# A change to a kernel

A Trainium2 kernel in raw Bass. Each change is traced through the code before it is run; then its result is given, and at the end why.

## The inputs

From the reference program:

~~~python
D_MODEL = 1024
BATCH = 1
SEQ = 2048
DEPTH = 1
HEAD_DIM = 64
MIX_WIDTH = D_MODEL
A_WIDTH = MIX_WIDTH // 4
A_HEADS = A_WIDTH // HEAD_DIM
CHUNK = 128
B_WIDTH = MIX_WIDTH // 2
B_HEADS = B_WIDTH // HEAD_DIM
B_KV_HEADS = B_HEADS // 4
KV_WIDTH = B_KV_HEADS * HEAD_DIM
WINDOW = 128
BLOCK = WINDOW
N_BUCKETS = 32
MAX_DISTANCE = 128
C_WIDTH = MIX_WIDTH - A_WIDTH - B_WIDTH
CONV_WIDTH = 31
IN_WIDTH = 2 * A_WIDTH + B_WIDTH + 2 * KV_WIDTH + 2 * C_WIDTH
N_EXPERTS = 32
N_GROUPS = 4
EXPERTS_PER_GROUP = N_EXPERTS // N_GROUPS
TOP_K = 2
D_EXPERT = D_MODEL // 2
MOE_BLOCK = 128
ALPHA = (2 * DEPTH) ** 0.25
BETA = (8 * DEPTH) ** -0.25
LN_EPS = 1e-5
ADA_SCALE = 0.2
NEG_INF = -1e30
kernel_name = 'hybrid_gmlp_swa_conformer_grouped_moe_encoder'
_drawn_inputs = setup_inputs
def setup_inputs(seed: int = 0) -> dict:
    key = jax.random.key(seed)
    ks = iter(jax.random.split(key, 40))
    def nrm(shape, s=1.0):
        return s * jax.random.normal(next(ks), shape, jnp.float32)
    L = DEPTH
    return {
        'x': nrm((BATCH, SEQ, D_MODEL)),
        'c': nrm((BATCH, D_MODEL)),
        'ada_w': nrm((L, D_MODEL, 6 * D_MODEL), ADA_SCALE * D_MODEL ** -0.5),
        'ada_b': nrm((L, 6 * D_MODEL), 0.02),
        'w_in': nrm((L, D_MODEL, IN_WIDTH), D_MODEL ** -0.5),
        'b_in': nrm((L, IN_WIDTH), 0.02),
        'gmlp_ln_g': 1.0 + nrm((L, A_WIDTH), 0.02),
        'gmlp_ln_b': nrm((L, A_WIDTH), 0.02),
        'gmlp_ws': nrm((L, A_HEADS, CHUNK, CHUNK), CHUNK ** -0.5),
        'gmlp_bs': 1.0 + nrm((L, A_HEADS, CHUNK), 0.02),
        'attn_sink': nrm((L, B_HEADS), 0.5),
        'conv_w': nrm((L, CONV_WIDTH, C_WIDTH), CONV_WIDTH ** -0.5),
        'conv_b': nrm((L, C_WIDTH), 0.02),
        'conv_ln_g': 1.0 + nrm((L, C_WIDTH), 0.02),
        'conv_ln_b': nrm((L, C_WIDTH), 0.02),
        'w_out': nrm((L, MIX_WIDTH, D_MODEL), BETA * MIX_WIDTH ** -0.5),
        'b_out': nrm((L, D_MODEL), 0.02),
        'ln_mix_g': 1.0 + nrm((L, D_MODEL), 0.02),
        'ln_mix_b': nrm((L, D_MODEL), 0.02),
        'w_gate': nrm((L, N_EXPERTS, D_MODEL, D_EXPERT), D_MODEL ** -0.5),
        'w_up': nrm((L, N_EXPERTS, D_MODEL, D_EXPERT), D_MODEL ** -0.5),
        'w_down': nrm((L, N_EXPERTS, D_EXPERT, D_MODEL), BETA * D_EXPERT ** -0.5),
        'ln_ffn_g': 1.0 + nrm((L, D_MODEL), 0.02),
        'ln_ffn_b': nrm((L, D_MODEL), 0.02),
        'rel_bias': nrm((N_BUCKETS, B_HEADS), 0.5),
        'router_w': nrm((D_MODEL, N_EXPERTS), D_MODEL ** -0.5),
        'router_bias': nrm((N_EXPERTS,), 0.01),
    }
def setup_inputs(seed=0):
    import zlib
    import numpy as np
    out = dict(_drawn_inputs(seed))
    spreads = {}
    factors = {'gmlp_ln_g': 3.631,
     'gmlp_ln_b': 4.599,
     'gmlp_bs': 3.406,
     'attn_sink': 8.0,
     'conv_ln_g': 3.731,
     'conv_ln_b': 6.593,
     'ln_ffn_g': 2.827,
     'ln_ffn_b': 2.91}
    for name, (base, spread) in spreads.items():
        noise = np.random.default_rng([zlib.crc32(name.encode()), seed]).standard_normal(out[name].shape)
        drawn = base * np.exp(spread * noise) if base else spread * noise
        out[name] = __import__('jax').numpy.asarray(drawn.astype(out[name].dtype))
    for name, factor in factors.items():
        out[name] = (out[name] * factor).astype(out[name].dtype)
    return out
~~~

## The kernel

This version passes the check below. Parts that the changes do not touch are left out, as marked.

~~~python
import math
from contextlib import ExitStack
import numpy as np
import concourse.bass as bass
from concourse import mybir
ALU = mybir.AluOpType
ACT = mybir.ActivationFunctionType
AX = mybir.AxisListType
F32 = mybir.dt.float32
F32R = mybir.dt.float32r
I32 = mybir.dt.int32
P = 128
D = 1024
SEQ = 2048
TILES = SEQ // P
DC = D // P
HD = 64
A_W, A_HEADS = 256, 4
B_W, B_HEADS, KV_HEADS = 512, 8, 2
C_W, TAPS = 256, 31
# ... lines 21 to 30 left out
E, GROUPS, EPG = 32, 4, 8
# ... lines 32 to 36 left out
HALF = 512
ROWS = 32
QUARTERS = P // ROWS
QUARTER = D // QUARTERS
# ... lines 41 to 47 left out
PAD_TILES = 2
RING = 4
# ... lines 50 to 57 left out
CONST = {}
# ... lines 59 to 84 left out
    turn = expert_turns()
# ... lines 86 to 125 left out
def wait_apart(engine, met, *waits):
    waits = [(sem, value if isinstance(value, int) else engine.to_reg(value)) for sem, value in waits]
    if any(not isinstance(value, int) for _, value in waits):
        engine.wait_ge(*met)
    for sem, value in waits:
        engine.wait_ge(sem, value)
def row_of(ap, t):
    return ap[bass.ds(t, 1)].rearrange("a p n -> (a p) n")
GATE, VALUE, SGU_V, SGU_U, KEY, VAL, QUERY = range(7)
# ... lines 135 to 142 left out
EDGE = 32
# ... lines 144 to 146 left out
LN_WINDOWS = (((0, 512), (512, 496)), ((0, 352), (352, 344), (696, 344)))
# ... lines 148 to 174 left out
def project_tokens(nc, io, keep):
    with ExitStack() as ctx:
        def sb(name, shape, dt=F32):
            return ctx.enter_context(nc.sbuf_tensor(name, shape, dt))
        def sem(name):
            keep["done_semaphores"].append(nc.alloc_semaphore(name=name))
            return keep["done_semaphores"][-1]
        const = keep["const"]
        C = {k: const[:, a:b] for k, (a, b) in CONST.items()}
# ... lines 184 to 232 left out
        banks = [ctx.enter_context(nc.psum_tensor(f"proj_bank{b}", [P, HALF], F32)) for b in range(8)]
# ... lines 234 to 239 left out
        late_landed = [sem(f"ada_late_landed_{i}") for i in range(2)]
# ... lines 241 to 295 left out
        def _(sp):
# ... lines 297 to 349 left out
            def store_q(n):
                h, p, m, side = unit_of(n)
                at = units_up_to(n, (QUERY,)) - 1
# ... lines 353 to 433 left out
        def _(pe):
# ... lines 435 to 473 left out
            def shift_bias():
                pe.wait_ge(params_landed, 16 * N_PARAMS)
                for c in range(2):
                    for hh in range(2):
                        rows, head = slice(HD * hh, HD * hh + HD), 2 * c + hh
# ... lines 479 to 507 left out
            def transpose_sgu(macro):
# ... lines 509 to 516 left out
                for i in range(4):
                    for c in range(2):
                        at = (i % 2) * A_W + c * P
# ... lines 520 to 588 left out
        def _(dve):
            tt, ts, stt, copy = (nc.vector.tensor_tensor, nc.vector.tensor_scalar, nc.vector.scalar_tensor_tensor,
# ... lines 591 to 687 left out
            def gate_sgu(macro):
# ... lines 689 to 698 left out
                for c in range(2):
                    index = ya_index(macro, c)
# ... lines 701 to 703 left out
            def centre(h):
                for w in range(len(LN_WINDOWS[h])):
                    n, at = LN_WINDOWS[h][w][1], windows_before(h, w)
                    dve.wait_ge(mean_filled, at + 1)
                    tt(conv[:, :, conv_cols(h, w)], conv[:, :, conv_cols(h, w)],
                       banks[LN_BANKS[w]][:, 0:n].unsqueeze(1).to_broadcast([P, CC, n]), ALU.subtract
                       ).then_inc(cen_ready, 1)
            def invert(h, windows):
                for w in windows:
                    n, at = LN_WINDOWS[h][w][1], windows_before(h, w)
# ... lines 714 to 726 left out
            def split_yc(h, windows):
                for w in windows:
                    n = LN_WINDOWS[h][w][1]
                    for c in range(CC):
                        index = yc_index(h, w, c)
# ... lines 732 to 734 left out
            for h in range(2):
                taps = convolve(h)
                for r in range(PER_HALF):
                    n = PER_HALF * h + r
                    _, p, m, side = unit_of(n)
                    macro, kind, bank = 2 * h + m, kind_of(n), banks[bank_of(n)]
# ... lines 741 to 744 left out
                    bias = b_in[:, chunk:chunk + 1]
                    if kind == VALUE:
# ... lines 747 to 752 left out
                        at = EDGE + HALF * m
# ... lines 754 to 788 left out
                    if h == 0 and r in (11, 20):
# ... lines 790 to 794 left out
                        rows = slice(0, P // 2) if part == 0 else slice(0, P)
# ... lines 796 to 823 left out
        def _(act):
            af = nc.scalar.activation
# ... lines 826 to 839 left out
            def modulate(macro, k):
                act.wait_ge(x_landed[k // 2], 64 + 16 * (macro - 1))
                af(raw_x(macro, k), raw_x(macro, k), ACT.Identity, bias=mod[:, k:k + 1],
                   scale=mod[:, DC + k:DC + k + 1]).then_inc(x_mod_act, 1)
# ... lines 844 to 847 left out
            for k in range(DC):
                act.wait_ge(mod_ready, k + 1)
                act.wait_ge(x_landed[k % 4], 32 * (k // 4 + 1))
                af(x_raw[:, k, :], x_raw[:, k, :], ACT.Identity, bias=mod[:, k:k + 1],
                   scale=mod[:, DC + k:DC + k + 1]).then_inc(x_mod_act, 1)
# ... lines 853 to 862 left out
            def high_ya(macro):
                for c in range(2):
                    index = ya_index(macro, c)
# ... lines 866 to 869 left out
            def square(h):
                for w in range(len(LN_WINDOWS[h])):
                    act.wait_ge(cen_ready, windows_before(h, w) + 1)
                    af(y_win[:, :, conv_cols(h, w)], conv[:, :, conv_cols(h, w)], ACT.Square).then_inc(sq_ready, 1)
            def root(h):
                for w in range(len(LN_WINDOWS[h])):
                    act.wait_ge(var_filled, windows_before(h, w) + 1)
                    af(std[:, conv_cols(h, w)], banks[LN_BANKS[w]][:, 0:LN_WINDOWS[h][w][1]], ACT.Sqrt,
                       bias=C["eps"]).then_inc(std_ready, 1)
            def silu(h, windows):
                for w in windows:
                    cols, n = conv_cols(h, w), LN_WINDOWS[h][w][1]
                    at = windows_before(h, w)
                    act.wait_ge(norm_ready, at + 1)
                    for c in range(CC):
                        last = af(conv[:, c, cols], conv[:, c, cols], ACT.Silu, bias=cw[:, c, TAPS + 2:TAPS + 3],
                                  scale=cw[:, c, TAPS + 1:TAPS + 2])
                    last.then_inc(silu_ready, 1)
                    act.wait_ge(silu_ready, at + 1)
                    for c in range(CC):
                        index = yc_index(h, w, c)
# ... lines 891 to 893 left out
            def late_silu(w):
                cols, n, at = conv_cols(1, w), LN_WINDOWS[1][w][1], windows_before(1, w)
                act.wait_ge(norm_ready, at + 1)
                for c in range(CC):
                    last = af(conv[:, c, cols], conv[:, c, cols], ACT.Silu, bias=cw[:, c, TAPS + 2:TAPS + 3],
                              scale=cw[:, c, TAPS + 1:TAPS + 2])
# ... lines 900 to 911 left out
            for n in range(UNITS):
# ... lines 913 to 919 left out
                kind, bank, macro = kind_of(n), banks[bank_of(n)], 2 * h + m
                bias = b_in[:, 2 * p + side:2 * p + side + 1]
# ... lines 922 to 950 left out
                elif kind == QUERY:
                    act.wait_ge(q_bias_ready, 1)
                    at = units_up_to(n, (QUERY,)) - 1
# ... lines 954 to 998 left out
        def _(pool):
            ps = nc.gpsimd
            for macro in range(MACROS):
                pool.wait_ge(v_eps_ready, macro + 1)
                ps.tensor_tensor(v_rstd[:, :], v_var[:, :], C["minus_half"].to_broadcast([P, 4]), ALU.pow
                                 ).then_inc(v_rstd_ready, 1)
# ... lines 1005 to 1024 left out
def attend_tokens(nc, io, keep):
    with ExitStack() as ctx:
        def sb(name, shape, dt=F32):
            return ctx.enter_context(nc.sbuf_tensor(name, shape, dt))
        def sem(name):
            return ctx.enter_context(nc.semaphore(name))
        const = keep["const"]
        C = {k: const[:, a:b] for k, (a, b) in CONST.items()}
# ... lines 1033 to 1049 left out
        r, xn, h2, x1 = (sb(n, [P, D]) for n in ("r", "xn", "h2", "x1"))
# ... lines 1051 to 1083 left out
        S = [ctx.enter_context(nc.psum_tensor(f"psum_scores{g}", [P, HALF], F32)) for g in range(2)]
# ... lines 1085 to 1102 left out
        wo_filled, r_ready, eps_ready, rstd_ready, shift_ready, xn_ready, h2_ready, x1_ready = (
# ... lines 1104 to 1113 left out
        spare_steps, spare_cleared = sem("spare_steps"), sem("spare_cleared")
# ... lines 1115 to 1120 left out
        LAST, LAST_PAIR = TILES - 1, TILES // 2 - 1
# ... lines 1122 to 1197 left out
        def _(pe):
# ... lines 1199 to 1210 left out
            def scores(t, i):
# ... lines 1212 to 1217 left out
                for at, (ql, kl) in enumerate(((0, 0), (0, 1), (1, 0))):
                    for g in range(KV_HEADS):
                        rows = slice(HD * g, HD * g + HD)
# ... lines 1221 to 1248 left out
            def weigh(t, chunks):
# ... lines 1250 to 1254 left out
                for c, b in list(enumerate(blocks_of_tile(t)))[chunks.start:chunks.stop]:
                    for g in range(KV_HEADS):
                        rows = slice(HD * g, HD * g + HD)
# ... lines 1258 to 1261 left out
            def transpose_h2(t):
                rows = last_h2 if t == LAST else h2[:, :]
# ... lines 1264 to 1347 left out
        def _(dve):
            tt, ts, stt, copy = (nc.vector.tensor_tensor, nc.vector.tensor_scalar, nc.vector.scalar_tensor_tensor,
# ... lines 1350 to 1558 left out
            def modulate_last():
                dve.wait_ge(pT_filled, B_HEADS * TILES)
                stt(last_h2, r[:, :], r_stat[:, 12:13], h2_gain[:, :], ALU.subtract, ALU.mult).then_inc(h2_steps, 1)
                dve.wait_ge(rstd_ready, TILES)
# ... lines 1563 to 1567 left out
            def keep_last_x1(part):
                if part == 0:
                    stt(last_x1, r[:, :], r_stat[:, 12:13], x1_gain[:, :], ALU.subtract, ALU.mult).then_inc(x1_steps, 1)
                else:
                    dve.wait_ge(x1_steps, TILES)
                    stt(last_x1, last_x1, r_stat[:, 15:16], x1_shift[:, :], ALU.mult, ALU.add).then_inc(x1_ready, 1)
            def block_table():
# ... lines 1575 to 1581 left out
                ts(over, C["block_starts"][0:E, :], counts[:, 0:1], None, ALU.is_lt).then_inc(table_steps, made.one())
# ... lines 1583 to 1585 left out
                ts(n_blocks, n_blocks, 1.0, None, ALU.add).then_inc(n_blocks_ready, 1)
# ... lines 1587 to 1604 left out
                ts(expert, n_ended, float(E - 1), None, ALU.min).then_inc(table_steps, made.one())
                ts(live, n_ended, E - 0.5, None, ALU.is_lt).then_inc(table_steps, made.one())
# ... lines 1607 to 1610 left out
                stt(started, n_passed, 0.5, live, ALU.is_lt, ALU.mult).then_inc(table_steps, made.one())
                stt(column, n_passed, float(E), expert, ALU.mult, ALU.add).then_inc(table_steps, made.one())
                after()
                stt(coming, gu_slot, 4.0, started, ALU.mult, ALU.add).then_inc(table_steps, made.one())
                stt(now, expert, 8.0, started, ALU.mult, ALU.add).then_inc(table_steps, made.one())
                stt(column, column, C["dead_column"], live, ALU.subtract, ALU.mult).then_inc(table_steps, made.one())
                after()
                ts(now, now, 2.0, None, ALU.mult).then_inc(table_steps, made.one())
                ts(list_column[:, :], column, C["dead_column"], None, ALU.add).then_inc(column_ready, 1)
# ... lines 1620 to 1626 left out
            for s in range(TILES + 1):
# ... lines 1628 to 1653 left out
                if s == 2:
                    dve.wait_ge(rows_landed, 64)
                    tt(h2[:, :], x1_shift[:, :], h2_gain[:, :], ALU.mult).then_inc(setup_steps, 1)
                    dve.wait_ge(setup_steps, 3)
                    tt(h2_shift[:, :], h2_shift[:, :], h2[:, :], ALU.add).then_inc(setup_steps, 1)
                    tt(h2_gain[:, :], h2_gain[:, :], x1_gain[:, :], ALU.mult).then_inc(setup_steps, 1)
                    dve.wait_ge(setup_steps, 5)
                    for norm_row in (x1_gain, x1_shift):
                        ts(norm_row[:, :], norm_row[:, :], ALPHA, None, ALU.mult).then_inc(setup_steps, 1)
# ... lines 1663 to 1683 left out
        def _(act):
            af = nc.scalar.activation
# ... lines 1686 to 1693 left out
            def exponentials(t, i):
# ... lines 1695 to 1697 left out
                for g in range(KV_HEADS):
                    h = QPAIRS * g + i
                    act.wait_ge(scores_read, B_HEADS * t + 2 * i + g + 1)
                    af(probs[:, h, 0:n], probs[:, h, 0:n], ACT.Exp, bias=neg_max[:, h:h + 1], scale=-1.0,
                       accum_out=p_sum[:, h:h + 1]).then_inc(exp_ready, 1)
# ... lines 1703 to 1710 left out
            for s in range(STEPS):
# ... lines 1712 to 1717 left out
                if z is not None:
                    act.wait_ge(sink_arg_ready, z + 1)
                    act.wait_ge(exp_ready, B_HEADS * (z + 1))
                    af(sink_exp[:, :], sink_arg[:, :], ACT.Exp).then_inc(sink_exp_ready, 1)
# ... lines 1722 to 1760 left out
        def _(pool):
            ps = nc.gpsimd
# ... lines 1763 to 1765 left out
            ps.memset(spare, 0).then_inc(spare_steps, 1)
            pool.wait_ge(spare_steps, 1)
            for t in range(TILES, TILES + PAD_TILES):
                pool.dma_start(io["x1"][t], x1[:, :]).then_inc(spare_cleared, 16)
                pool.dma_start(io["h2"][t], x1[:, :]).then_inc(spare_cleared, 16)
            pool.wait_ge(spare_cleared, 32 * PAD_TILES)
            ps.tensor_copy(spare.rearrange("p (n k a) -> p n k a", a=2, k=P)[:, :, :, 0],
                           C["pad_rows"].unsqueeze(1).to_broadcast([P, LIST_COLS * ROWS // P // P, P])
                           ).then_inc(spare_steps, 1)
            pool.wait_ge(spare_steps, 2)
            pool.dma_start(io["list_clear"], spare).then_inc(spare_cleared, 16)
            pool.wait_ge(spare_cleared, 32 * PAD_TILES + 16)
            ps.tensor_scalar(spare[0:1, 0:2 * P].rearrange("p (k a) -> p k a", a=2)[:, :, 0], C["pad_rows"][0:1, :],
                             float(QUARTERS * P), None, ALU.add).then_inc(spare_steps, 1)
            pool.wait_ge(spare_steps, 3)
            pool.dma_start(io["list_dead"], spare[0:1, 0:2 * P]).then_inc(spare_cleared, 16)
            pool.wait_ge(spare_cleared, 32 * PAD_TILES + 32)
            for s in range(STEPS):
                out = tile_at(s, 2)
                if out is not None:
                    pool.wait_ge(eps_ready, out + 1)
                    if 0 < out < LAST:
                        pool.wait_ge(xn_ready, out)
                    ps.tensor_tensor(r_stat[:, 15:16], r_stat[:, 14:15], C["minus_half"], ALU.pow
                                     ).then_inc(rstd_ready, 1)
                if (u := pair_at(s, 7)) is not None:
                    if u >= 2:
                        pool.wait_ge(ids_scattered[u % 2], 64 * (u // 2))
                    ps.tensor_copy(entry[:, u % 2, :, :, 0], C["token_rows"][:, 2 * u:2 * u + 2].unsqueeze(2
                                   ).to_broadcast([P, 2, 2])).then_inc(token_ready, 1)
                    pool.wait_ge(token_ready, u + 1)
                    pool.wait_ge(addr_ready, u + 1)
                    pool.wait_ge(route_kept, u + 1)
                    for i in range(2):
                        for choice in range(2):
# ... lines 1801 to 1806 stand in the diff
        def sb(name, shape, dt=F32):
            return ctx.enter_context(nc.sbuf_tensor(name, shape, dt))
        return {
            "gate_up_now": sb("gate_up_now", [P, DC, 2 * DE]),
            "down_now": sb("down_now", [P, EC, D]),
            "gate_up_raw": sb("gate_up_raw", [P, GU_SLOTS, DC, 2 * DE]),
            "down_raw": sb("down_raw", [P, DOWN_SLOTS, EC, D]),
# ... lines 1814 to 1816 left out
def run_experts(nc, io, keep):
    with ExitStack() as ctx:
        def sb(name, shape, dt=F32):
            return ctx.enter_context(nc.sbuf_tensor(name, shape, dt))
        def sem(name):
            return ctx.enter_context(nc.semaphore(name))
        const = keep["const"]
        C = {k: const[:, a:b] for k, (a, b) in CONST.items()}
# ... lines 1825 to 1827 left out
        down_raw, down_now = tiles["down_raw"], tiles["down_now"]
        reserved = sb("expert_tiles_reserved", [P, keep["expert_width"]])
        x_rows, x_now = sb("x_rows", [P, RING, QUARTER]), sb("x_now", [P, QUARTER])
        xT = sb("xT", [P, DC, ROWS])
        gate_silu, hidden = sb("gate_silu", [P, P]), sb("hidden", [P, P])
        hT = sb("hT", [P, EC, ROWS])
        y_rows, gain2 = sb("y_rows", [P, RING, QUARTER]), sb("gain2", [P, QUARTER])
        first_list, first_index = sb("first_list", [P, 2], I32), sb("first_index", [P, 1], I32)
        block_lists = [sb(f"block_lists_{i}", [P, ROWS, 2], I32) for i in range(2)]
        list_column, table = C["list_column"].bitcast(I32), keep["table"]
        rows_apart, weights_apart = sb("rows_apart", [P, 2, QUARTERS, ROWS]), sb("weights_apart", [P, 2, QUARTERS, ROWS])
# ... lines 1839 to 1846 stand in the diff
        lists_landed, ids_scattered = [sem(f"block_lists_landed_{i}") for i in range(2)], keep["ids_scattered"]
# ... lines 1848 to 1854 stand in the diff
            sem("sum_ready"), sem("mean_ready"), sem("squares_ready"), sem("var_ready"), sem("rstd_ready"),
            sem("centred"), sem("out_ready"))
        gu_landed, down_landed = keep["gate_up_landed"], keep["down_landed"]
        gu_by_act, gu_by_dve = sem("gu_copied_by_act"), sem("gu_copied_by_dve")
        down_by_act, down_by_dve = sem("down_copied_by_act"), sem("down_copied_by_dve")
        gu_freed, down_freed = sem("gu_raw_freed"), sem("down_raw_freed")
        row_index_ready, add_index_ready = sem("row_index_ready"), sem("add_index_ready")
        x_gathered = [sem(f"x_gathered_{i}") for i in range(RING)]
# ... lines 1863 to 1867 left out
        y_added = [sem(f"y_added_{i}") for i in range(RING)]
        def table_value(engine, row, j, low, high):
            return engine.value_load(table[0:1, row, bass.ds(j, 1)], min_val=low, max_val=high)
        def raw_chunk(raw, slot, k):
            return raw[:, bass.ds(slot, 1), k, :].rearrange("p a b -> p (a b)")
        def blocks(engine, but=0):
            return table_value(engine, N_ALL, but, BLOCKS_MIN - but, BLOCKS_MAX - but)
        def parts_of(word):
            next_first, first = word & 1, (word >> 1) & 1
            return next_first, first, word >> 4, ((word >> 2) & 3).with_bounds(min_val=0, max_val=GU_SLOTS - 1)
        def in_ring(tile, j):
            return tile[:, bass.ds(j % RING, 1), :].rearrange("p a b -> p (a b)")
        def quarter_of(tile, q):
# ... lines 1881 to 1886 stand in the diff
        def _(sp):
            for scattered in ids_scattered:
                sp.wait_ge(scattered, 16 * TILES)
            for q in range(QUARTERS):
                sp.dma_start(quarter_of(first_list, q), io["list"][0:ROWS, :]).then_inc(first_list_landed, 16)
            def load_gate_up(e):
                for piece in range(DC // PIECE):
                    sp.wait_ge(gu_landed[piece], 16 * e)
                    if e > GU_SLOTS:
                        sp.wait_ge(gu_freed, e - GU_SLOTS + 1)
# ... lines 1897 to 1907 left out
            for q in range(QUARTERS):
                sp.dma_start(quarter_of(gain2, q), io["mods"][3:4, q * QUARTER:(q + 1) * QUARTER].to_broadcast(
                    [ROWS, QUARTER])).then_inc(gain2_landed, 16)
            for e in range(GU_SLOTS, E):
                load_gate_up(e)
                load_down(e - 1)
            load_down(E - 1)
            sp.wait_ge(down_freed, E)
# ... lines 1916 to 1927 stand in the diff
            ps = nc.gpsimd
            def number_of(index, j):
                return ps.tensor_copy(index[:, :], row_numbers[:, bass.ds(j, 1)])
            def gather(j, i):
                if not isinstance(j, int) or j >= RING:
                    wait_apart(pool, (numbers_ready, 1), (x_kept, j - RING + 1))
                if isinstance(j, int) and j < RING:
                    index = row_numbers[:, j:j + 1]
                else:
                    index = row_index[i][:, 0:1]
                    number_of(row_index[i], j).then_inc(row_index_ready, 1)
# ... lines 1939 to 1945 stand in the diff
                    pool.sem_inc(y_room, 1)
                elif not isinstance(turn, int) or turn > 0:
                    wait_apart(pool, (numbers_ready, 1), (y_added[last], 16 * turn))
# ... lines 1949 to 1961 stand in the diff
                pool.wait_ge(scattered, 16 * TILES)
            for i, n in enumerate((P, NJ - P)):
                pool.indirect_dma_start(block_lists[i][0:n, :, :].rearrange("p a b -> p (a b)"), None, io["list_blocks"],
                                        bass.IndirectOffsetOnAxis(list_column[0:n, i:i + 1], 0)
                                        ).then_inc(lists_landed[i], 16)
            pool.wait_ge(first_quartered, 1)
            pool.indirect_dma_start(x_rows[:, 0, :], None, io["h2_rows"],
                                    bass.IndirectOffsetOnAxis(first_index[:, 0:1], 0)).then_inc(x_gathered[0], 16)
            last_round = (blocks(pool, but=RING) + (RING - 1)) // RING
            pool.wait_ge(numbers_ready, 1)
            for i in range(1, RING):
# ... lines 1973 to 1988 stand in the diff
            after_p = NJ - P
            def spread_lists():
                for i, n in enumerate((P, after_p)):
                    pe.wait_ge(apart_ready, i + 1)
                    for bank, apart in zip(L, (rows_apart, weights_apart)):
# ... lines 1994 to 1996 left out
            def gate_up(j):
# ... lines 1998 to 2000 left out
                for k in range(DC):
                    if isinstance(j, int) and j == 0:
                        pe.wait_ge(gu_landed[k // PIECE], 16)
                    elif k in GU_BY_ACT:
                        pe.wait_ge(gu_by_act, len(GU_BY_ACT) * j + (GU_BY_ACT.index(k) + 1))
                    else:
                        pe.wait_ge(gu_by_dve, len(GU_BY_DVE) * j + (GU_BY_DVE.index(k) + 1))
# ... lines 2008 to 2029 left out
        def _(act):
            af = nc.scalar.activation
# ... lines 2032 to 2036 left out
            def copy_down(e, slot, j):
                for c in DOWN_BY_ACT:
                    act.wait_ge(down_landed[c // PIECE], 16 * (e + 1))
                    act.wait_ge(down_chunk_done, EC * j + (c + 1))
                    nc.scalar.copy(down_now[:, c, :], raw_chunk(down_raw, slot, c)).then_inc(down_by_act, 1)
            def silu(j):
# ... lines 2043 to 2045 left out
                af(gate_silu[:, :], GU[:, 0:P], ACT.Silu).then_inc(silu_ready, 1)
            def keep_x(j):
                for i in range(RING):
                    if not isinstance(j, int) or j >= i:
                        act.wait_ge(x_gathered[i], (j + (RING - i)) // RING * 16)
# ... lines 2051 to 2053 left out
            def step(j):
# ... lines 2055 to 2061 left out
                with act.Else():
                    act.sem_inc(gu_by_act, len(GU_BY_ACT))
                if isinstance(j, int) and j == 0:
                    act.sem_inc(gu_freed, 1)
                else:
# ... lines 2067 to 2089 stand in the diff
            act.sem_inc(gu_by_act, len(GU_BY_ACT))
            act.sem_inc(down_by_act, len(DOWN_BY_ACT))
            act.wait_ge(spread, 1)
            nc.scalar.copy(row_numbers[:, :], L[0][:, 0:NJ]).then_inc(numbers_ready, 1)
            keep_x(0)
            step(0)
            n = blocks(act)
            for j in range(1, RING - 1):
# ... lines 2098 to 2119 stand in the diff
                                 nc.vector.tensor_copy)
            reduce = nc.vector.tensor_reduce
            def take_apart(i):
                n = P if i == 0 else NJ - P
                dve.wait_ge(lists_landed[i], 16)
                listed = block_lists[i][0:n, :, :].unsqueeze(1)
                copy(weights_apart[0:n, i], listed[:, :, :, 1].bitcast(F32).to_broadcast([n, QUARTERS, ROWS])
                     ).then_inc(lists_taken, 1)
                tt(rows_apart[0:n, i], listed[:, :, :, 0].to_broadcast([n, QUARTERS, ROWS]),
                   C["quarters"][0:n, :].rearrange("p (a b) -> p a b", a=QUARTERS), ALU.add
# ... lines 2130 to 2135 left out
            def copy_down(e, slot, j):
                for c in DOWN_BY_DVE:
                    dve.wait_ge(down_landed[c // PIECE], 16 * (e + 1))
                    dve.wait_ge(down_chunk_done, EC * j + (c + 1))
                    copy(down_now[:, c, :], raw_chunk(down_raw, slot, c)).then_inc(down_by_dve, 1)
# ... lines 2141 to 2160 left out
            def free_down(e):
                dve.wait_ge(down_by_act, len(DOWN_BY_ACT) * (e + 1))
                dve.wait_ge(down_by_dve, len(DOWN_BY_DVE) * (e + 1))
                dve.sem_inc(down_freed, 1)
            def step(j):
# ... lines 2166 to 2172 left out
                with dve.Else():
                    dve.sem_inc(gu_by_dve, len(GU_BY_DVE))
# ... lines 2175 to 2181 left out
            dve.sem_inc(gu_by_dve, len(GU_BY_DVE))
            dve.sem_inc(down_by_dve, len(DOWN_BY_DVE))
            take_apart(0)
            take_apart(1)
            turn_x(0)
            dve.wait_ge(spread, 1)
            copy(weights[:, :], L[1][:, 0:NJ]).then_inc(weights_ready, 1)
            free_down(0)
            dve.wait_ge(weights_ready, 1)
            step(0)
            dve.wait_ge(gain2_landed, 16 * QUARTERS)
            n = blocks(dve)
            with dve.Fori(1, n) as j:
                step(j)
            weigh_rows(n - 1)
# ... lines 2197 to 2216 stand in the diff
            name: ctx.enter_context(nc.sbuf_tensor(name, shape, dt))
            for name, shape, dt in (("const", [P, CONST_W], F32), ("carry", [P, E], F32),
                                    ("table", [1, TABLE_ROWS, NJ], I32))
        }
        keep["done_semaphores"] = []
# ... lines 2222 to 2239 left out
def kernel(**inputs):
# ... lines 2241 to 2244 left out
    def rows(v):
# ... lines 2246 to 2301 left out
    io = {k: nc.dram_tensor(f"in_{k}", v.shape, mybir.dt.from_np(v.dtype), kind="ExternalInput").ap()
          for k, v in arrays.items()}
    io["out"] = nc.dram_tensor("out", (TILES, P, D), F32, kind="ExternalOutput").ap()
    io["toe"] = nc.dram_tensor("toe_rows", (B_HEADS, P, 4 * P), F32, kind="Internal")
    io["x1"] = nc.dram_tensor("x1_kept", (TILES + PAD_TILES, P, D), F32, kind="Internal").ap()
    io["h2"] = nc.dram_tensor("h2_kept", (TILES + PAD_TILES, P, D), F32, kind="Internal").ap()
    io["toe_row"] = nc.dram_tensor("toe_row_kept", (B_HEADS, 4 * P), F32, kind="Internal").ap()
    io["wo"] = nc.dram_tensor("w_out_kept", (WO_ROWS, P, 2, D), F32, kind="Internal").ap()
    io["mods"] = nc.dram_tensor("mod_rows_kept", (4, D), F32, kind="Internal").ap()
# ... lines 2311 to 2316 stand in the diff
    io["list"] = lists
    io["list_clear"] = lists[0:ROWS * LIST_COLS, :].rearrange("(p n) a -> p (n a)", p=P)
    io["list_dead"] = lists[ROWS * LIST_COLS:, :].rearrange("(p n) a -> p (n a)", p=1)
    io["list_blocks"] = lists.rearrange("(p n) a -> p (n a)", n=ROWS)
    build(nc, io)
    r = run_bass_kernel_spmd(nc, [{f"in_{k}": v for k, v in arrays.items()}], core_ids=[0])
    return np.asarray(r.results[0]["out"]).reshape(1, SEQ, D)
~~~

## The check

Each version is built for the chip and then run in the instruction-level simulator with its race detector on. The run must end, and the outputs must be finite and agree with the reference within bounds. A version can fail by a data race, a semaphore race, a deadlock, NaN or inf, wrong values, a read of memory that it has not written, or a refusal by the build. The simulator fills memory that was never written with NaN and refuses most reads of bytes that still belong to an earlier tile.

## Change 1, to the kernel above

~~~diff
--- before.py
+++ after.py
@@ -1801,6 +1801,8 @@
                             pool.indirect_dma_start(
                                 io["list"], bass.IndirectOffsetOnAxis(addr[:, u % 2, i, choice:choice + 1], 0),
                                 entry[:, u % 2, i, choice, :], None).then_inc(ids_scattered[u % 2], 16)
+FINAL_ORDER = tuple(range(12)) + (TILES,) + tuple(range(12, TILES))
+LATE_SUM_AT = 8
 EXPERT_WIDTH = (DOWN_SLOTS + 1) * EC * D + (GU_SLOTS + 1) * DC * 2 * DE
 def expert_tiles(nc):
     with ExitStack() as ctx:
@@ -1839,8 +1841,10 @@
         row_numbers, weights = sb("row_numbers", [P, NJ], I32), sb("row_weights", [P, NJ])
         row_index = [sb(f"row_index_{i}", [P, 1], I32) for i in range(RING)]
         add_index = [sb(f"add_index_{i}", [P, 1], I32) for i in range(RING)]
+        late_index = [sb(f"late_index_{i}", [P, 1], I32) for i in range(RING)]
+        late_token, zeros = sb("late_token", [P, 1], I32), sb("zeros", [P, QUARTER])
         sums, minus_mean, squares, var_eps, rstd = (
-            sb(name, [P, TILES]) for name in ("sums", "minus_mean", "squares", "var_eps", "rstd"))
+            sb(name, [P, TILES + 1]) for name in ("sums", "minus_mean", "squares", "var_eps", "rstd"))
         GU, Y = (ctx.enter_context(nc.psum_tensor(f"psum_{n}", [P, HALF], F32)) for n in ("gate_up", "y"))
         L = [ctx.enter_context(nc.psum_tensor(f"psum_{n}", [P, HALF], F32)) for n in ("row_numbers", "row_weights")]
         first_list_landed = sem("first_list_landed")
@@ -1848,7 +1852,10 @@
         apart_ready, spread, numbers_ready, weights_ready = (
             sem("rows_apart_ready"), sem("rows_spread"), sem("row_numbers_ready"), sem("row_weights_ready"))
         lists_taken = sem("lists_taken_apart")
-        gain2_landed, all_added = sem("gain2_landed"), sem("all_added")
+        gain2_landed, early_added = sem("gain2_landed"), sem("early_added")
+        late_steps, late_cleared, late_gathered, late_added, late_stored = (
+            sem("late_index_steps"), sem("late_cleared"), sem("late_gathered"), sem("late_rows_added"),
+            sem("late_rows_stored"))
         out_rows_landed, out_stored = sem("out_rows_landed"), sem("out_stored")
         late_landed = [sem(f"late_landed_{t}") for t in range(TILES)]
         sum_ready, mean_ready, squares_ready, var_ready, rstd_ready, centred, out_ready = (
@@ -1881,6 +1888,8 @@
             return tile[ROWS * q:ROWS * (q + 1)]
         def late(t):
             return gu_raw[:, t // DC, t % DC, :]
+        late_x, late_y = late(TILES), late(TILES + 1)
+        late_at = FINAL_ORDER.index(TILES)
         out_gain, out_shift = down_raw[:, 0, 0, :], down_raw[:, 0, 1, :]
         block = ctx.enter_context(nc.Block())
         @block.sync
@@ -1916,12 +1925,13 @@
             sp.dma_start(out_gain, io["ln_ffn_g"]).then_inc(out_rows_landed, 16)
             sp.dma_start(out_shift, io["ln_ffn_b"]).then_inc(out_rows_landed, 16)
             sp.wait_ge(gu_freed, E)
-            sp.wait_ge(all_added, 1)
+            sp.wait_ge(early_added, 1)
             for t in range(TILES):
                 sp.dma_start(late(t), io["x1"][t]).then_inc(late_landed[t], 16)
-            for t in range(TILES):
-                sp.wait_ge(out_ready, t + 1)
-                sp.dma_start(io["out"][t], late(t)).then_inc(out_stored, 16)
+            for at, t in enumerate(FINAL_ORDER):
+                if t < TILES:
+                    sp.wait_ge(out_ready, at + 1)
+                    sp.dma_start(io["out"][t], late(t)).then_inc(out_stored, 16)
             sp.wait_ge(out_stored, 16 * TILES)
         @block.gpsimd
         def _(pool):
@@ -1939,7 +1949,7 @@
                     wait_apart(pool, (numbers_ready, 1), (row_index_ready, j - (RING - 1)))
                 pool.indirect_dma_start(x_rows[:, i, :], None, io["h2_rows"], bass.IndirectOffsetOnAxis(index, 0)
                                         ).then_inc(x_gathered[i], 16)
-            def add_rows(j, i, turn):
+            def add_rows(j, i, turn, target):
                 last = (i + 1) % RING
                 if i == RING - 1:
                     wait_apart(pool, (numbers_ready, 1), (y_added[last], 16 * (turn + 1)))
@@ -1949,13 +1959,39 @@
                     pool.sem_inc(y_room, 1)
                 number_of(add_index[i], j).then_inc(add_index_ready, 1)
                 wait_apart(pool, (numbers_ready, 1), (add_index_ready, j + 1), (y_ready, j + 2))
-                pool.indirect_dma_start(io["x1_rows"], bass.IndirectOffsetOnAxis(add_index[i][:, 0:1], 0),
+                pool.indirect_dma_start(target, bass.IndirectOffsetOnAxis(add_index[i][:, 0:1], 0),
                                         y_rows[:, i, :], None, compute_op=ALU.add).then_inc(y_added[i], 16)
-            def round_of(turn, with_next=True):
+            def round_of(turn):
                 for i in range(RING):
-                    if with_next:
-                        gather(RING * turn + RING + i, i)
-                    add_rows(RING * turn + i, i, turn)
+                    gather(RING * turn + RING + i, i)
+                    add_rows(RING * turn + i, i, turn, io["x1_rows"])
+            def clear_late():
+                for i in range(RING):
+                    number_of(late_index[i], RING * last_round + i).then_inc(late_steps, 1)
+                pool.wait_ge(late_steps, RING + 1)
+                for i in range(RING):
+                    pool.indirect_dma_start(io["late_rows"], bass.IndirectOffsetOnAxis(late_index[i][:, 0:1], 0),
+                                            zeros[:, :], None).then_inc(late_cleared, 16)
+                pool.dma_start(io["late"][TILES - 1, P - 1:P, :].rearrange("p (q d) -> (p q) d", q=QUARTERS),
+                               zeros[0:QUARTERS, :]).then_inc(late_cleared, 16)
+                for i in range(RING):
+                    rows = slice(ROWS * i, ROWS * (i + 1))
+                    ps.tensor_scalar(late_token[rows, :], late_index[i][rows, :], -float(i), 1.0 / QUARTERS, ALU.add,
+                                     ALU.mult).then_inc(late_steps, 1)
+                pool.wait_ge(late_steps, 2 * RING + 1)
+                ps.tensor_scalar(late_token[:, :], late_token[:, :], float(SEQ - 1), None, ALU.min
+                                 ).then_inc(late_steps, 1)
+                pool.wait_ge(late_cleared, 16 * (RING + 1))
+            def add_late():
+                for i in range(1, RING):
+                    wait_apart(pool, (numbers_ready, 1), (y_added[i], 16 * last_round))
+                pool.sem_inc(early_added, 1)
+                for i in range(RING):
+                    add_rows(RING * last_round + i, i, last_round, io["late_rows"])
+            def gather_late(rows, out):
+                pool.indirect_dma_start(out, None, rows, bass.IndirectOffsetOnAxis(late_token[:, 0:1], 0)
+                                        ).then_inc(late_gathered, 16)
+            ps.memset(zeros[:, :], 0.0).then_inc(late_steps, 1)
             pool.sem_inc(y_room, RING)
             pool.sem_inc(y_ready, 1)
             for scattered in ids_scattered:
@@ -1973,16 +2009,25 @@
                 gather(i, i)
             pool.wait_ge(keep["x1_stored"], 16 * TILES)
             round_of(0)
+            clear_late()
             with pool.Fori(1, last_round) as turn:
                 round_of(turn)
-            round_of(last_round, with_next=False)
+            add_late()
+            pool.wait_ge(gu_freed, E)
+            gather_late(io["x1_tokens"], late_x)
             for i in range(RING):
                 wait_apart(pool, (numbers_ready, 1), (y_added[i], 16 * (last_round + 1)))
                 wait_apart(pool, (numbers_ready, 1), (x_gathered[i], 16 * (last_round + 1)))
-            for t in range(TILES):
-                pool.wait_ge(var_ready, t + 1)
-                ps.tensor_tensor(rstd[:, t:t + 1], var_eps[:, t:t + 1], C["minus_half"], ALU.pow
+            gather_late(io["late_tokens"], late_y)
+            for at in range(TILES + 1):
+                pool.wait_ge(var_ready, at + 1)
+                ps.tensor_tensor(rstd[:, at:at + 1], var_eps[:, at:at + 1], C["minus_half"], ALU.pow
                                  ).then_inc(rstd_ready, 1)
+            pool.wait_ge(out_ready, late_at + 1)
+            pool.wait_ge(out_stored, 16 * TILES)
+            pool.indirect_dma_start(io["out_tokens"], bass.IndirectOffsetOnAxis(late_token[:, 0:1], 0), late_x, None
+                                    ).then_inc(late_stored, 16)
+            pool.wait_ge(late_stored, 16)
         @block.tensor
         def _(pe):
             mm = nc.tensor.matmul
@@ -2067,23 +2112,27 @@
                     with act.If(first > 0):
                         act.sem_inc(gu_freed, 1)
                         copy_down(expert, expert & 1, j - 1)
-            def add_up(t):
-                act.wait_ge(late_landed[t], 16)
-                if t > 0:
-                    act.wait_ge(sum_ready, t)
-                af(down_raw[:, 0, 2, :], late(t), ACT.Copy, accum_out=sums[:, t:t + 1]).then_inc(sum_ready, 1)
-            def negate_mean(t):
-                act.wait_ge(sum_ready, t + 1)
-                af(minus_mean[:, t:t + 1], sums[:, t:t + 1], ACT.Copy, scale=-1.0 / D).then_inc(mean_ready, 1)
-            def square(t):
-                act.wait_ge(mean_ready, t + 1)
-                if t > 0:
-                    act.wait_ge(squares_ready, t)
-                af(down_raw[:, 0, 3, :], late(t), ACT.Square, bias=minus_mean[:, t:t + 1],
-                   accum_out=squares[:, t:t + 1]).then_inc(squares_ready, 1)
-            def variance(t):
-                act.wait_ge(squares_ready, t + 1)
-                af(var_eps[:, t:t + 1], squares[:, t:t + 1], ACT.Identity, bias=C["eps"], scale=1.0 / D
+            def add_up(at):
+                t = FINAL_ORDER[at]
+                if t < TILES:
+                    act.wait_ge(late_landed[t], 16)
+                else:
+                    act.wait_ge(late_added, 1)
+                if at > 0:
+                    act.wait_ge(sum_ready, at)
+                af(down_raw[:, 0, 2, :], late(t), ACT.Copy, accum_out=sums[:, at:at + 1]).then_inc(sum_ready, 1)
+            def negate_mean(at):
+                act.wait_ge(sum_ready, at + 1)
+                af(minus_mean[:, at:at + 1], sums[:, at:at + 1], ACT.Copy, scale=-1.0 / D).then_inc(mean_ready, 1)
+            def square(at):
+                act.wait_ge(mean_ready, at + 1)
+                if at > 0:
+                    act.wait_ge(squares_ready, at)
+                af(down_raw[:, 0, 3, :], late(FINAL_ORDER[at]), ACT.Square, bias=minus_mean[:, at:at + 1],
+                   accum_out=squares[:, at:at + 1]).then_inc(squares_ready, 1)
+            def variance(at):
+                act.wait_ge(squares_ready, at + 1)
+                af(var_eps[:, at:at + 1], squares[:, at:at + 1], ACT.Identity, bias=C["eps"], scale=1.0 / D
                    ).then_inc(var_ready, 1)
             act.wait_ge(first_list_landed, 16 * QUARTERS)
             af(first_index[:, :], first_list[:, 0:1], ACT.Identity, bias=C["quarter"]).then_inc(first_quartered, 1)
@@ -2098,22 +2147,19 @@
                 step(j)
             with act.Fori(RING - 1, n) as j:
                 step(j)
-            for i in range(RING):
-                act.wait_ge(y_added[i], (n + (RING - 1 - i)) // RING * 16)
-            act.sem_inc(all_added, 1)
             act.wait_ge(out_rows_landed, 32)
             add_up(0)
             add_up(1)
             negate_mean(0)
-            for t in range(TILES):
-                if t + 2 < TILES:
-                    add_up(t + 2)
-                if t + 1 < TILES:
-                    negate_mean(t + 1)
-                square(t)
-                if t > 0:
-                    variance(t - 1)
-            variance(TILES - 1)
+            for at in range(TILES + 1):
+                if at + 2 < TILES + 1:
+                    add_up(at + 2)
+                if at + 1 < TILES + 1:
+                    negate_mean(at + 1)
+                square(at)
+                if at > 0:
+                    variance(at - 1)
+            variance(TILES)
         @block.vector
         def _(dve):
             tt, ts, stt, copy = (nc.vector.tensor_tensor, nc.vector.tensor_scalar, nc.vector.scalar_tensor_tensor,
@@ -2197,20 +2243,25 @@
             dve.wait_ge(y_ready, n + 1)
             dve.sem_inc(y_ready, RING - 1)
             dve.wait_ge(out_rows_landed, 32)
-            def centre(t):
-                dve.wait_ge(squares_ready, t + 1)
-                stt(late(t), late(t), minus_mean[:, t:t + 1], out_gain, ALU.add, ALU.mult
+            def centre(at):
+                t = FINAL_ORDER[at]
+                dve.wait_ge(squares_ready, at + 1)
+                stt(late(t), late(t), minus_mean[:, at:at + 1], out_gain, ALU.add, ALU.mult
                     ).then_inc(centred, 1)
-            def scale(t):
-                dve.wait_ge(rstd_ready, t + 1)
-                dve.wait_ge(centred, t + 1)
-                stt(late(t), late(t), rstd[:, t:t + 1], out_shift, ALU.mult, ALU.add
+            def scale(at):
+                t = FINAL_ORDER[at]
+                dve.wait_ge(rstd_ready, at + 1)
+                dve.wait_ge(centred, at + 1)
+                stt(late(t), late(t), rstd[:, at:at + 1], out_shift, ALU.mult, ALU.add
                     ).then_inc(out_ready, 1)
             centre(0)
-            for t in range(TILES):
-                if t + 1 < TILES:
-                    centre(t + 1)
-                scale(t)
+            for at in range(TILES + 1):
+                if at == LATE_SUM_AT:
+                    dve.wait_ge(late_gathered, 32)
+                    tt(late_x, late_x, late_y, ALU.add).then_inc(late_added, 1)
+                if at + 1 < TILES + 1:
+                    centre(at + 1)
+                scale(at)
 def build(nc, io):
     with ExitStack() as ctx:
         keep = {
@@ -2311,6 +2362,10 @@
     io["q"] = nc.dram_tensor("q_kept", (TILES, P, QPAIRS, 2, P), F32, kind="Internal").ap()
     io["ya"] = nc.dram_tensor("ya_kept", (TILES, P, 2, 2, P), F32, kind="Internal").ap()
     io["yc"] = nc.dram_tensor("yc_kept", (P, CC, 2, SEQ), F32, kind="Internal").ap()
+    io["late"] = nc.dram_tensor("late_kept", (TILES + PAD_TILES, P, D), F32, kind="Internal").ap()
+    io["late_rows"] = io["late"].rearrange("t p (q d) -> (t p q) d", q=QUARTERS)
+    io["x1_tokens"], io["late_tokens"], io["out_tokens"] = (
+        io[name].rearrange("t p d -> (t p) d") for name in ("x1", "late", "out"))
     io["h2_rows"] = io["h2"].rearrange("t p (q d) -> (t p q) d", q=QUARTERS)
     io["x1_rows"] = io["x1"].rearrange("t p (q d) -> (t p q) d", q=QUARTERS)
     lists = nc.dram_tensor("expert_lists", (ROWS * (LIST_COLS + RING), 2), I32, kind="Internal").ap()
~~~

### Trace

1. Hunks in order.
 - Two constants: `FINAL_ORDER` = 0..11, 16, 12..15, and `LATE_SUM_AT` = 8.
 - New SBUF tiles `late_index[4]`, `late_token`, `zeros`; the statistics tiles widen to 17 columns.
 - `all_added` becomes `early_added`; five `late_*` semaphores are added.
 - `late_x = late(16)`, `late_y = late(17)`, `late_at` = 12.
 - SP loads x1 after `early_added` and stores in `FINAL_ORDER`.
 - Pool: `add_rows` gets a target; `clear_late`, `add_late`, `gather_late` and a final scatter are added.
 - ACT: statistics are indexed by place, and the `y_added` waits go.
 - DVE: the late sum is added and the loops run 17 trips.
 - DRAM: `late_kept` and token views.

2. Slots. `late(16)` is `gu_raw[:, 2, 0, :]` and `late(17)` is `gu_raw[:, 2, 1, :]`, so `GU_SLOTS` must be at least 3. Its definition is left out. `parts_of` masks the slot with `& 3`, while the two-slot down ring uses `expert & 1`, which agrees with three. Three slots plus "now" take 4 × 32 KiB = 128 KiB. With two down slots plus "now", 48 KiB more gives 176 KiB. Growth is about 1 KiB for `zeros`, 20 bytes for the indices and 20 for the statistics. The full sum cannot be formed.

3. Round count. `last_round = (blocks - 4 + 3) // 4`, or ceil(n/4) - 1. With 4096 choices and 32 rows a block, n is at least 128, so `last_round` is at least 31 and round 0 is never the last. `round_of(0)` and the Fori cover turns 0..last_round-1 into x1. Turn last_round-1 gathers blocks 4·last_round + i, the ones `add_late` uses. Nothing is gathered twice or missed.

4. Is every early add complete at `early_added`? `add_late` waits on `y_added[1..3]` at 16·last_round. For ring place 0, `add_rows` at i = 3 of turn last_round-1 already waited `(y_added[last], 16 * (turn + 1))` with last = 0, the same value. So all four are complete before `pool.sem_inc(early_added, 1)`. SP then reads x1 while the remaining adds go to `late_rows`, a different tensor. The removed ACT waits guarded x1 loads, now guarded here. ACT's scratch in `down_raw` still follows `out_rows_landed`, which follows SP's `down_freed, E`.

5. `late_steps`: memset 1, four copies reach 5, and `wait_ge(late_steps, RING + 1)` is 5. Four conversions reach 9 = 2·RING+1, also waited. The min reaches 10 and has no wait of its own. Could a gather read a stale `late_token`? Turn 1 onward issues later Pool copies, `number_of(row_index[i], j)` and `number_of(add_index[i], j)`, and waits for their completion through `add_index_ready, j + 1`. The Trainium skill describes Pool completion as all eight cores done, each core taking instructions in turn. A later completion therefore covers the min on every core, and at least 30 such waits precede `gather_late`.

6. Index arithmetic. In `late_index[i]`, partition 32q + r holds 4·token + q. Rows 32i..32i+31 of index i have q = i, so subtracting i and multiplying by 0.25 gives the exact token of block i, row r. 128 tokens fill 128 partitions. Pad tokens start at 2048 and become 2047 by the min. Values stay below 2^24, exact in fp32.

7. Initial data of `late_kept`. All four quarters of every late row are cleared by the scatters through the same numbers that `add_rows` later uses. Row 2047, gathered for pads, is cleared by the plain DMA: `[1, 1024]` split to `[4, 256]` against `zeros[0:4]`. `late_cleared` reaches 5 × 16 = 80 = `16 * (RING + 1)` before any add. Pad rows 2048..2303 fit in 18 tiles. No unwritten row is gathered.

8. Do the five clears overlap? Token 2047, if a last-round block lists it, would get zero twice from unordered DMAs. The value is zero either way and one wait closes them all. Whether the detector objects to equal-valued writes by one queue cannot be told from the code. `add_rows` likewise keeps up to three accumulates in flight, and there the Trainium skill warns that additions to the same bytes can be lost. The split leaves that exposure as before, with no new in-flight depth.

9. Gathers into slot 2. Pool waits `gu_freed, E` before writing `late_x` and, in queue order, `late_y`, the same condition SP uses for slots 0 and 1. `late_y` additionally follows `y_added[0..3]` at 16·(last_round+1), so all late adds have landed. DVE waits `late_gathered` 32, the total of both.

10. Duplicate tokens. A token in two late blocks would appear on two partitions. Both gather the same complete x1 and late rows and go through the same per-partition arithmetic, so the final scatter writes equal rows. The Trainium skill says one writer's data stays for a repeated index; here either is right. Several 2047 pads behave alike, and their row is correct because the unselected late row is zero.

11. Cycle check in the final pass. DVE at place 8 has finished `scale(7)` and `centre(8)`. `scale(7)` needs `rstd_ready` 8, hence `var_ready` 8, which ACT issues in its trip 8. ACT first blocks on `late_added` in trip 10 at `add_up(12)`. Pool issues both gathers before its rstd loop. Later, `centre(9)` needs square 9, issued before trip 10. ACT's call after its loop gives variance 16, and from it follow rstd 17 and `out_ready` 17. No cycle. For SP, place 12 is skipped, tile 12 waits 14, and tile 15 waits 17.

12. Output overlap: Pool waits `out_ready` 13 and `out_stored` 256 before overwriting late rows, then `late_stored` 16. SP's stale copies of those rows are complete by then.

13. `ps.memset(zeros[:, :], 0.0)` runs before the `ids_scattered` waits. Could `zeros` lie on `entry`, `addr` or `last_x1`, still read by the previous phase's DMAs? The other printed plain SBUF writes outside the weight tiles come after that wait. Placement of those tiles and any closing waits of the earlier phase are in left-out lines, so this stays an unproved risk.

14. Weighing: ordering, counts, indices and initialisation all agree in the printed lines. The riskiest new access is the gather of `late_y`, closed by `y_added[i], 16 * (last_round + 1)` after `late_cleared`. The early memset and overlapping zero writes remain possible but unshown. The forecast is a pass.

Verdict before the run: it passes the check (chance of passing: 66 in 100).

### Result

The version failed with a data race.

~~~text
RaceCondition: Serialization hazard (Pool instruction with Q7 core 2 reading SBUF partitions 32-47 then Pool instruction with Q7 core 0 reading SBUF partitions 32-47): the earlier instruction completes at semaphore $162 >= 32 and engine Pool has only waited for $162 >= 16 when the current instruction issues; two Q7 cores both reading, or both writing, the same 16 SBUF partitions at the same time can corrupt data and hang the Pool engine (seen on trn2 hardware). Make the Pool engine wait for the earlier instruction's completion before it issues the current one.
Earlier instruction:
I-9566 :  PL DMACopy out=[dt.float32@x_rows_set+512:[[1024, 128], [1, 256]]] in=[dt.float32@h2_kept_set:[[256, 9216], [1, 256]], dt.int32@row_index_2_set:[[1, 128], [1, 1]], R[Pool_last_index_9564]] queue=qPoolDynamic mode=Copy oob_is_err=True cce_op=AluOpType.bypass single_packet=False ant_dge_precooked=False  update:S[x_gathered_2]+=16
Current instruction:
I-9634 :  PL TensorScalarPtr out=[dt.int32@late_token_set+32:[[1, 32], [1, 1]]] in=[dt.int32@late_index_1_set+32:[[1, 32], [1, 1]], -1, 0.25] op0=AluOpType.add reverse0=False op1=AluOpType.mult reverse1=False apply_transpose=False is_tensor_scalar_addr=False is_scalar_tensor_tensor=False is_tensor_tensor_scan=False negate_second_output=False  update:S[late_index_steps]++1
~~~

## Trying a fix

The message pairs the `x_gathered_2` gather with the second conversion in `clear_late`. The gather reads all 128 partitions of `row_index[2]`, so core 2 serves partitions 32-47. The conversion starts at partition 32, so its core 0 serves them. Block 2 and block 6 bring that semaphore to 32; only 16 is waited for. The new partial-partition `ps.tensor_scalar` set this off: the core split shifts there, whereas full-width index work keeps one core per partition group. The same slip threatens the turn-0 gather of block 7, the turn-0 adds of blocks 1 to 3 reading `add_index` and the clears reading `late_index`, whose wait comes too late. A repair must supply all those completions before the conversions. Waiting there keeps the slices. The unwaited `late_token` minimum gets its own wait too.

~~~diff
--- before.py
+++ after.py
@@ -1975,4 +1975,8 @@
                 pool.dma_start(io["late"][TILES - 1, P - 1:P, :].rearrange("p (q d) -> (p q) d", q=QUARTERS),
                                zeros[0:QUARTERS, :]).then_inc(late_cleared, 16)
+                pool.wait_ge(late_cleared, 16 * (RING + 1))
+                for i in range(RING):
+                    pool.wait_ge(x_gathered[i], 32)
+                    pool.wait_ge(y_added[i], 16)
                 for i in range(RING):
                     rows = slice(ROWS * i, ROWS * (i + 1))
@@ -1982,5 +1986,5 @@
                 ps.tensor_scalar(late_token[:, :], late_token[:, :], float(SEQ - 1), None, ALU.min
                                  ).then_inc(late_steps, 1)
-                pool.wait_ge(late_cleared, 16 * (RING + 1))
+                pool.wait_ge(late_steps, 2 * RING + 2)
             def add_late():
                 for i in range(1, RING):
~~~

Before the conversions each `x_gathered` reaches 32, each `y_added` 16 and `late_cleared` 80; all these transfers are already issued, and later increments follow the waits in Pool order. `late_steps` reaches 10 with the minimum. No tile grows and no cycle appears. The remaining risks are faults hidden behind this one: overlapping zero writes, two late accumulates to one row, or the repeated token 2047 in the final scatter. A pass is more likely than not. Chance of passing: 70 in 100.

The patched version passed the check.

The passing run confirms that the added waits remove the message and that no second fault shows on these inputs; the patched version was not run on a chip. The patch cures the fault but orders a little more than needed: the slice at partition 0 needs no shifted-core wait, yet its conversion stands after all of them. The wait on `y_added[0]` at 16 adds no order, since `round_of(0)` already made it, so of the turn-0 adds only the other three were open. The try's "must" is too strict: a conversion on another engine would use no Q7 core and need none of these waits for this hazard. It gives up the overlap of those transfers with the conversions. The wait on `late_steps` was not tested alone.

## Why change 1 failed

A Pool compute instruction counts its Q7 cores from its operand's start partition, which is settled, and two cores both reading, or both writing, the same 16 partitions are the hazard that the message names. Before the change, the printed Pool operands started at partition 0, so each core kept its own partitions although gathers were in flight. A chip could be harmed: the message reports corruption and hangs on trn2 hardware.

The trace in hindsight. Step 6 examined `rows = slice(ROWS * i, ROWS * (i + 1))` only for its arithmetic, and step 5 only for `late_steps`. Neither asked which core reads a slice that starts at 32, 64 or 96, or which Pool DMA was still reading there. The printed order `round_of(0)` then `clear_late()`, with no wait on `x_gathered[2]` at 32, showed an open index read. The clearing scatters were open too, since the failing version waits for `late_cleared` only after the conversions; the patched version closes them, but no run tested that hunk alone.

The counts of 5, 9 and 80 hold. Steps 8 and 14 left the overlapping zero writes as an open risk, not a fault; the patched version keeps that risk and passes on these inputs. The forecast in step 14 weighed those and the early memset, and missed the unwaited pair. Its statements that ordering agrees in the printed lines and that the gather of `late_y` is the riskiest new access were false.

To carry over. When a Pool compute instruction works on a slice that does not start at partition 0, work out which core serves each 16 partitions. Wherever it and another Pool instruction, before or after it, both read or both write the same 16 partitions with different cores, even in different tiles, check that Pool waits for the earlier one's completion before it issues the later. The index read of an indirect Pool DMA counts as a read.
